# A change to a kernel

A Trainium2 kernel in Tile for eight cores. Each change is traced through the code before it is run; then its result is given, and at the end why.

## The inputs

From the reference program:

~~~python
D_MODEL = 1024
BATCH = 1
SEQ = 1024
DEPTH = 1
CHUNK = 64
Q_BLOCK = 128
N_HEADS_ATTN = 8
HEAD_DIM = 64
V_HEAD_DIM = 2 * HEAD_DIM
QK_WIDTH = N_HEADS_ATTN * 2 * HEAD_DIM
ATTN_WIDTH = N_HEADS_ATTN * V_HEAD_DIM
POOL_WINDOWS = (2, 4, 8, 16)
N_POOL_GROUPS = len(POOL_WINDOWS)
POOL_WIDTH = D_MODEL
POOL_GROUP_WIDTH = POOL_WIDTH // N_POOL_GROUPS
N_BRANCHES = 2
IN_WIDTH = 2 * QK_WIDTH + ATTN_WIDTH + POOL_WIDTH + N_BRANCHES * D_MODEL
D_FF = 4 * D_MODEL
NUM_BUCKETS = 32
MAX_DISTANCE = 128
NORM_EPS = 1e-6
SUBLN_EPS = 1e-5
NEG_INF = -1e30
kernel_name = "chunk_causal_diffattn_pool_gated_hybrid"
_drawn_inputs = setup_float32
def setup_float32(seed: int = 0) -> dict:
    key = jax.random.key(0)
    ks = jax.random.split(key, 20)
    f32 = jnp.float32
    nrm = lambda k, shape, s: jax.random.normal(k, shape, f32) * s
    return {
        "x": nrm(ks[0], (BATCH, SEQ, D_MODEL), 1.0),
        "ln_mix_g": 1.0 + nrm(ks[1], (DEPTH, D_MODEL), 0.02),
        "w_in": nrm(ks[2], (DEPTH, D_MODEL, IN_WIDTH), D_MODEL ** -0.5),
        "rel_bias_table": nrm(ks[3], (NUM_BUCKETS, N_HEADS_ATTN), 0.5),
        "lambda_q1": nrm(ks[4], (DEPTH, HEAD_DIM), 0.1),
        "lambda_k1": nrm(ks[5], (DEPTH, HEAD_DIM), 0.1),
        "lambda_q2": nrm(ks[6], (DEPTH, HEAD_DIM), 0.1),
        "lambda_k2": nrm(ks[7], (DEPTH, HEAD_DIM), 0.1),
        "subln_g": 1.0 + nrm(ks[8], (DEPTH, V_HEAD_DIM), 0.02),
        "w_proj_attn": nrm(ks[9], (DEPTH, ATTN_WIDTH, D_MODEL), ATTN_WIDTH ** -0.5),
        "w_pool_grp": nrm(ks[10], (DEPTH, N_POOL_GROUPS, POOL_GROUP_WIDTH, POOL_GROUP_WIDTH), POOL_GROUP_WIDTH ** -0.5),
        "pool_scale": 1.0 + nrm(ks[11], (DEPTH, POOL_WIDTH), 0.02),
        "w_proj_pool": nrm(ks[12], (DEPTH, POOL_WIDTH, D_MODEL), POOL_WIDTH ** -0.5),
        "w_out": nrm(ks[13], (DEPTH, D_MODEL, D_MODEL), D_MODEL ** -0.5),
        "ln_mlp_g": 1.0 + nrm(ks[14], (DEPTH, D_MODEL), 0.02),
        "w_mlp_up": nrm(ks[15], (DEPTH, D_MODEL, D_FF), D_MODEL ** -0.5),
        "w_mlp_down": nrm(ks[16], (DEPTH, D_FF, D_MODEL), D_FF ** -0.5),
        "ln_final_g": 1.0 + nrm(ks[17], (D_MODEL,), 0.02),
    }
def setup_float32(seed=0):
    import zlib
    import numpy as np
    out = dict(_drawn_inputs(seed))
    spreads = {}
    factors = {'ln_mix_g': 2.938,
     'lambda_k1': 4.504,
     'lambda_q2': 4.8,
     'subln_g': 53.491,
     'pool_scale': 17.472,
     'ln_mlp_g': 10.74,
     'ln_final_g': 8.198}
    for name, (base, spread) in spreads.items():
        noise = np.random.default_rng([zlib.crc32(name.encode()), seed]).standard_normal(out[name].shape)
        drawn = base * np.exp(spread * noise) if base else spread * noise
        out[name] = __import__('jax').numpy.asarray(drawn.astype(out[name].dtype))
    for name, factor in factors.items():
        out[name] = (out[name] * factor).astype(out[name].dtype)
    return out
def setup_inputs():
    return {k: jnp.asarray(v).astype(jnp.bfloat16) for k, v in setup_float32(0).items()}
~~~

## The kernel

This version passes the check below.

~~~python
import math
import numpy as np
import ml_dtypes
from concourse import mybir, bass
from concourse.libnrt import PhysicalAddress, get_dma_mask_from_physical, logical_to_physical_core_id
from concourse.kernels.custom_comms.operand import DstId, remote_transfer
BF = mybir.dt.bfloat16
F32 = mybir.dt.float32
ALU = mybir.AluOpType
ACTF = mybir.ActivationFunctionType
AX = mybir.AxisListType
GR = [list(range(8))]
P = 128
EPS = 1e-6
SUB_EPS = 1e-5
LAM_INIT = 0.8 - 0.6 * math.exp(-0.3 * 0)
def input_shard_spec():
    c = ("core_a", "core_b", "hbm")
    return {"rel_bias_table": (None, c)}
def _bucket(rel):
    nb, max_exact = 16, 8
    out = []
    for r in rel:
        n = abs(int(r))
        b = nb if r > 0 else 0
        if n < max_exact:
            out.append(b + n)
        else:
            v = np.log(np.float32(n) / np.float32(max_exact)) / np.float32(math.log(128 / max_exact)) * np.float32(nb - max_exact)
            out.append(b + min(max_exact + int(np.float32(v)), nb - 1))
    return out
def _onehot():
    rel = [n - 255 for n in range(384)]
    m = np.zeros((32, 384), np.float32)
    for n, b in enumerate(_bucket(rel)):
        m[b, n] += 1.0
        m[15, n] -= 1.0
    return m
def _band():
    t = np.zeros((8, 128, 4, 128), np.float32)
    tp, tt = np.meshgrid(np.arange(128), np.arange(128), indexing="ij")
    eye = np.eye(128, dtype=np.float32)
    for c in range(8):
        w = (2, 4, 8, 16)[c // 2]
        inside = (tt - tp >= 0) & (tt - tp < w)
        t[c, :, 0] = inside / w - eye
        t[c, :, 1] = (tt + 128 - tp < w) / w
        first = inside / np.minimum(tt + 1, w) - eye
        hi = first.astype(ml_dtypes.bfloat16).astype(np.float32)
        t[c, :, 2] = hi
        t[c, :, 3] = first - hi
    return t.reshape(8 * 128, 512).astype(ml_dtypes.bfloat16)
def _cores(arm):
    lg = arm.logical
    me = lg % 8
    node4 = arm.node_id_4 & 1
    phys = [logical_to_physical_core_id(lg - me + r, node4, trn_type="TRN2") for r in range(8)]
    return me, phys
def _a2a(tc, cc, sem, src, dst):
    for arm in tc.SwitchCoreId([mybir.EngineType.Pool], n=256):
        me, phys = _cores(arm)
        masks = [get_dma_mask_from_physical(phys[me], phys[r]) for r in range(8)]
        taken, tr = 0, []
        for r in sorted(range(8), key=lambda r: bin(masks[r]).count("1")):
            free = masks[r] & ~taken
            eng = [e for e in range(16) if free >> e & 1][:2]
            m = sum(1 << e for e in eng)
            taken |= m
            pa = PhysicalAddress.from_phys(phys[r])
            tr.append(remote_transfer(dst_ids=[DstId(rid=pa.rid, pnc=pa.pnc)], dma_engine_mask=m,
                                      remote_sem=cc.sems[sem].sem, src=src[:, r, :], dst=dst[:, me, :]))
        cc.remote_dma_fused(tr)
    cc.wait_inc(cc.sems[sem], 16, acquire=[dst[:]])
def _send0(tc, cc, sem, src, dst, waits=(), done=()):
    for arm in tc.SwitchCoreId([mybir.EngineType.Pool], n=256):
        me, phys = _cores(arm)
        m = get_dma_mask_from_physical(phys[me], phys[0])
        eng = [e for e in range(16) if m >> e & 1][:8]
        pa = PhysicalAddress.from_phys(phys[0])
        cc.remote_dma_fused([remote_transfer(dst_ids=[DstId(rid=pa.rid, pnc=pa.pnc)],
                                             dma_engine_mask=sum(1 << e for e in eng),
                                             remote_sem=cc.sems[sem].sem, src=src, dst=dst(me))],
                            local_sem=cc.sems[-1])
        if me == 0:
            for k, t in waits:
                cc.wait_inc(cc.sems[k], 64, acquire=[t[:]])
        if done:
            cc.wait_inc(cc.sems[-1], 8 * len(done), acquire_for_writing=list(done), block_collective=True)
def kernel(tc, ins, outs):
    nc = tc.nc
    out = outs[0]
    V, S, G, T, SP = nc.vector, nc.scalar, nc.gpsimd, nc.tensor, nc.sync
    ident_d = nc.inline_tensor(np.eye(128).astype(ml_dtypes.bfloat16), name="c_ident")
    flip_d = nc.inline_tensor(np.ascontiguousarray(np.eye(128)[::-1]).astype(ml_dtypes.bfloat16), name="c_flip")
    oh_d = nc.inline_tensor(_onehot().astype(ml_dtypes.bfloat16), name="c_onehot")
    band_d = nc.inline_tensor(_band(), name="c_band")
    x_d = ins["x"][0]
    win_d = ins["w_in"][0].rearrange("(k p) (s c) -> p k s c", p=P, s=6)
    with tc.sbuf_pool(name="keep", bufs=1) as kp, \
         tc.sbuf_pool(name="wts", bufs=13) as wp, \
         tc.sbuf_pool(name="work", bufs=2) as wk, \
         tc.sbuf_pool(name="small", bufs=4) as sp4, \
         tc.psum_pool(name="ps", bufs=2) as pp, \
         nc.allow_non_contiguous_dma(reason="small strided loads"), \
         nc.allow_low_precision(reason="bf16 operands"), \
         tc.manual_schedule():
        early = tc.sbuf_pool(name="early", bufs=1, side="right")
        ep = early.__enter__()
        xt = [ep.tile([P, 1024], BF, name=f"x{i}") for i in range(8)]
        win = [ep.tile([P, 8, P], BF, name=f"win{s}") for s in range(4)]
        wg = ep.tile([P, 8, 256], BF, name="wg")
        ident = kp.tile([P, P], BF, name="ident")
        flip = kp.tile([P, P], BF, name="flip")
        g1 = kp.tile([P, 8], BF, name="g1")
        tab = kp.tile([32, 1], BF, name="tab")
        oh = ep.tile([32, 384], BF, name="oh")
        for i in range(4):
            SP.dma_start(out=xt[i][:], in_=x_d[i * P:(i + 1) * P, :])
        G.dma_start(out=ident[:], in_=ident_d[:, :])
        G.dma_start(out=tab[:], in_=ins["rel_bias_table"][:, :])
        G.dma_start(out=oh[:], in_=oh_d[:, :])
        G.dma_start(out=g1[:], in_=ins["ln_mix_g"][0].rearrange("(k p) -> p k", p=P))
        G.dma_start(out=flip[:], in_=flip_d[:, :])
        pid = SP.partition_id()
        for s in range(3):
            SP.dma_start(out=win[s][:], in_=win_d[:, :, s, bass.ds(pid * P, P)])
        for i in range(4, 8):
            SP.dma_start(out=xt[i][:], in_=x_d[i * P:(i + 1) * P, :])
        warm = wk.tile([P, 1024], BF, name="at")
        V.memset(warm[:], 0.0)
        one = kp.tile([P, 1], F32, name="one")
        V.memset(one[:], 1.0)
        S.activation(out=one[:], in_=one[:], func=ACTF.Exp)
        def heat(n, cols=512):
            wps = pp.tile([P, 512], F32, name="mm")
            for _ in range(n):
                T.matmul(out=wps[:, :cols], lhsT=warm[:, 0:P], rhs=warm[:, :cols], start=True, stop=True)
        heat(12)
        bsb = kp.tile([1, 384], BF, name="bsb")
        hank = kp.tile([P, 256], BF, name="hank")
        bv = bsb[0:1, :]
        hsrc = bass.AP(tensor=bv.tensor, offset=bv.offset, ap=[[bv.ap[0][0], 1], [1, P], [1, 256]])
        def ld_hank():
            bps = pp.tile([P, 384], F32, name="mm")
            T.matmul(out=bps[0:1, :], lhsT=tab[:], rhs=oh[:], start=True, stop=True)
            S.copy(out=bsb[:], in_=bps[0:1, :])
            SP.dma_start(out=hank[:], in_=hsrc)
        mhalf = kp.tile([P, 1], F32, name="mhalf")
        V.memset(mhalf[:], -0.5)
        qz = ep.tile([P, 2, 1024], BF, name="qz")
        V.memset(qz[64:128, 0, :], 0.0)
        V.memset(qz[0:64, 1, :], 0.0)
        hT = ep.tile([P, 8, 1024], BF, name="hT")
        kT = ep.tile([P, 1024], BF, name="kT")
        vt = ep.tile([P, 8, P], BF, name="vt")
        ut = ep.tile([P, 8, P], BF, name="ut")
        ssq = kp.tile([P, 8, 2], F32, name="ssq")
        ms = kp.tile([P, 8], F32, name="ms")
        rs = kp.tile([P, 8], F32, name="rs")
        sqa = wk.tile([P, 1024], BF, name="p0")
        sqv = wk.tile([P, 1024], BF, name="p1")
        def stats(i):
            S.activation(out=sqa[:, 0:512], in_=xt[i][:, 0:512], func=ACTF.Square, scale=1.0 / 32, accum_out=ssq[:, i, 0:1])
            V.scalar_tensor_tensor(out=sqv[:, 0:512], in0=xt[i][:, 512:1024], scalar=1.0 / 1024, in1=xt[i][:, 512:1024], op0=ALU.mult, op1=ALU.mult, accum_out=ssq[:, i, 1:2])
        def rstd(i):
            V.scalar_tensor_tensor(out=ms[:, i:i + 1], in0=ssq[:, i, 0:1], scalar=EPS, in1=ssq[:, i, 1:2], op0=ALU.add, op1=ALU.add)
            G.tensor_tensor(out=rs[:, i:i + 1], in0=ms[:, i:i + 1], in1=mhalf[:], op=ALU.pow)
        def scale_x(i):
            V.tensor_scalar(out=xt[i][:], in0=xt[i][:], scalar1=rs[:, i:i + 1], scalar2=None, op0=ALU.mult)
        def trans(i, act):
            tp = pp.tile([P, 8, P], BF, name="tp")
            for k in range(8):
                T.transpose(out=tp[:, k, :], in_=xt[i][:, k * P:(k + 1) * P], identity=ident[:])
            if act:
                S.copy(out=hT[:, :, i * P:(i + 1) * P], in_=tp[:])
            else:
                V.tensor_copy(out=hT[:, :, i * P:(i + 1) * P], in_=tp[:])
        def fold(eng, w, c, k0=0, k1=8):
            eng.tensor_tensor(out=w[:, k0:k1, :], in0=w[:, k0:k1, :], in1=g1[:, k0:k1].unsqueeze(2).to_broadcast([P, k1 - k0, c]), op=ALU.mult)
        def pj(w, n):
            ps = pp.tile([P, 512], F32, name="mm")
            for k in range(8):
                T.matmul(out=ps[:], lhsT=w[:, k, :], rhs=hT[:, k, n * 512:(n + 1) * 512], start=(k == 0), stop=(k == 7))
            return ps
        def pj_q(n):
            sl = slice(n * 512, (n + 1) * 512)
            ps = pj(win[0], n)
            S.mul(out=qz[0:64, 0, sl], in_=ps[0:64, :], mul=0.125)
            S.mul(out=qz[64:128, 1, sl], in_=ps[64:128, :], mul=0.125)
        def pj_k(n):
            ps = pj(win[1], n)
            S.copy(out=kT[:, n * 512:(n + 1) * 512], in_=ps[:])
        def pj_tok(w, dst, n):
            ps = pp.tile([P, 4, P], F32, name="mm")
            for b in range(4):
                t0 = (n * 4 + b) * P
                for k in range(8):
                    T.matmul(out=ps[:, b, :], lhsT=hT[:, k, t0:t0 + P], rhs=w[:, k, :], start=(k == 0), stop=(k == 7))
            V.tensor_copy(out=dst[:, n * 4:(n + 1) * 4, :], in_=ps[:])
        stats(0)
        rstd(0)
        stats(1)
        rstd(1)
        scale_x(0)
        stats(2)
        rstd(2)
        scale_x(1)
        stats(3)
        trans(0, True)
        heat(1)
        rstd(3)
        scale_x(2)
        trans(1, False)
        scale_x(3)
        ld_hank()
        lamv = ep.tile([P, 4, 64], BF, name="lamv")
        for j, n in enumerate(("lambda_q1", "lambda_k1", "lambda_q2", "lambda_k2")):
            SP.dma_start(out=lamv[:, j, :], in_=ins[n][0].partition_broadcast(P))
        gsub = kp.tile([P, 1], BF, name="gsub")
        SP.dma_start(out=gsub[:], in_=ins["subln_g"][0].rearrange("(p o) -> p o", o=1))
        SP.dma_start(out=win[3][:], in_=win_d[:, :, 3, bass.ds(pid * P, P)])
        SP.dma_start(out=wg[:], in_=ins["w_in"][0].rearrange("(k p) c -> p k c", p=P)[:, :, bass.ds(pid * 256 + 4096, 256)])
        band = ep.tile([P, 4, P], BF, name="band")
        SP.dma_start(out=band[:], in_=band_d[bass.ds(pid * P, P), :].rearrange("p (a t) -> p a t", a=4))
        psc = kp.tile([P, 8], BF, name="psc")
        SP.dma_start(out=psc[:], in_=ins["pool_scale"][0].rearrange("(k p) -> p k", p=P))
        gm = kp.tile([P, 8], BF, name="gm")
        SP.dma_start(out=gm[:], in_=ins["ln_mlp_g"][0].rearrange("(k p) -> p k", p=P))
        wgrp = kp.tile([P, 4, 2, 256], BF, name="wgrp")
        SP.dma_start(out=wgrp[:], in_=ins["w_pool_grp"][0].rearrange("g (h p) d -> p g h d", p=P))
        xo = kp.tile([P, 1024], BF, name="xo")
        SP.dma_start(out=xo[:], in_=x_d[bass.ds(pid * P, P), :])
        gf = kp.tile([P, 1024], BF, name="gf")
        SP.dma_start(out=gf[:], in_=ins["ln_final_g"][:].partition_broadcast(P))
        def ld_cols(ap, j):
            return ap.rearrange("(k p) c -> p k c", p=P)[:, :, j * 512:(j + 1) * 512], [8, 512]
        def ld_rows(ap, j):
            return ap.rearrange("(k p) c -> p k c", p=P)[:, j * 4:(j + 1) * 4, :], [4, 1024]
        views = ([ld_cols(ins["w_proj_pool"][0], j) for j in range(2)] + [ld_cols(ins["w_proj_attn"][0], j) for j in range(2)]
                 + [ld_cols(ins["w_out"][0], j) for j in range(2)] + [ld_cols(ins["w_mlp_up"][0], j) for j in range(8)]
                 + [ld_rows(ins["w_mlp_down"][0], j) for j in range(8)])
        big = []
        def load(upto):
            first = len(big)
            for view, shape in views[first:upto]:
                t = wp.tile([P] + shape, BF, name="big")
                if first and len(big) == first:
                    G.memset(t[:, 0, 0:2], 0.0)
                SP.dma_start(out=t[:], in_=view)
                big.append(t)
        load(6)
        fold(G, win[0], P, 0, 4)
        fold(G, win[0], P, 4, 8)
        trans(2, True)
        heat(1)
        trans(3, False)
        fold(V, win[1], P)
        fold(G, win[2], P)
        for i in (4, 5):
            stats(i)
            rstd(i)
        pj_q(0)
        scale_x(4)
        scale_x(5)
        for i in (6, 7):
            stats(i)
            rstd(i)
        pj_k(0)
        trans(4, True)
        trans(5, False)
        lt = ep.tile([P, 64], F32, name="lt")
        ls = kp.tile([P, 2], F32, name="ls")
        for j in range(2):
            V.scalar_tensor_tensor(out=lt[:], in0=lamv[:, 2 * j, :], scalar=1.0, in1=lamv[:, 2 * j + 1, :], op0=ALU.mult, op1=ALU.mult, accum_out=ls[:, j:j + 1])
        V.memset(hank[64:128, 192:256], -1e30)
        le = kp.tile([P, 2], F32, name="le")
        S.activation(out=le[:], in_=ls[:], func=ACTF.Exp)
        scale_x(6)
        scale_x(7)
        pj_tok(win[2], vt, 0)
        trans(6, True)
        trans(7, False)
        fold(G, win[3], P)
        fold(G, wg, 256)
        nlam = kp.tile([P, 1], F32, name="nlam")
        V.scalar_tensor_tensor(out=nlam[:], in0=le[:, 1:2], scalar=-LAM_INIT, in1=le[:, 0:1], op0=ALU.add, op1=ALU.subtract)
        gsubf = kp.tile([P, 1], F32, name="gsubf")
        V.tensor_scalar(out=gsubf[:], in0=gsub[:], scalar1=1.0 - LAM_INIT, scalar2=None, op0=ALU.mult)
        srcz = kp.tile([P, 8, P], BF, name="srcz")
        dstz = kp.tile([P, 8, P], BF, name="dstz")
        srcg = kp.tile([P, 8, 256], BF, name="srcg")
        dstg = kp.tile([P, 8, 256], BF, name="dstg")
        oT = kp.tile([P, 8, P], BF, name="oT")
        def half_T(w, n, evac):
            box = []
            def u0():
                box.append(pp.tile([P, 512], F32, name="mm"))
                for k in range(4):
                    T.matmul(out=box[0][:], lhsT=w[:, k, :], rhs=hT[:, k, n * 512:(n + 1) * 512], start=(k == 0), stop=False)
            def u1():
                for k in range(4, 8):
                    T.matmul(out=box[0][:], lhsT=w[:, k, :], rhs=hT[:, k, n * 512:(n + 1) * 512], start=False, stop=(k == 7))
                return lambda: evac(box[0], n)
            return [u0, u1]
        def half_tok(w, dst, n):
            box = []
            def part(b0):
                for b in (b0, b0 + 1):
                    t0 = (n * 4 + b) * P
                    for k in range(8):
                        T.matmul(out=box[0][:, b, :], lhsT=hT[:, k, t0:t0 + P], rhs=w[:, k, :], start=(k == 0), stop=(k == 7))
            def u0():
                box.append(pp.tile([P, 4, P], F32, name="mm"))
                part(0)
            def u1():
                part(2)
                return lambda: S.copy(out=dst[:, n * 4:(n + 1) * 4, :], in_=box[0][:])
            return [u0, u1]
        def ev_q(ps, n):
            sl = slice(n * 512, (n + 1) * 512)
            S.mul(out=qz[0:64, 0, sl], in_=ps[0:64, :], mul=0.125)
            S.mul(out=qz[64:128, 1, sl], in_=ps[64:128, :], mul=0.125)
        def ev_k(ps, n):
            S.copy(out=kT[:, n * 512:(n + 1) * 512], in_=ps[:])
        def ev_g(j):
            def ev(ps, n):
                S.activation(out=srcg[:, n * 4:(n + 1) * 4, j * P:(j + 1) * P], in_=ps[:].rearrange("p (b t) -> p b t", t=P), func=ACTF.Tanh, scale=0.5)
            return ev
        def pj_z(n):
            def u():
                ps = pp.tile([P, 4, P], F32, name="mm")
                for b in range(4):
                    t = n * 4 + b
                    mats = [(t, 2), (t, 3)] if t == 0 else [(t, 0), (t - 1, 1)]
                    for e, (tb, m) in enumerate(mats):
                        T.matmul(out=ps[:, b, :], lhsT=ut[:, tb, :], rhs=band[:, m, :], start=(e == 0), stop=(e == 1))
                return lambda: S.copy(out=srcz[:, n * 4:(n + 1) * 4, :], in_=ps[:])
            return [u]
        zz = kp.tile([P, 8, P], BF, name="zz")
        def grp(h):
            def u():
                ps = pp.tile([P, 4, P], F32, name="mm")
                for q in range(4):
                    g, d = 2 * h + q // 2, q % 2
                    for e in range(2):
                        T.matmul(out=ps[:, q, :], lhsT=wgrp[:, g, e, d * P:(d + 1) * P], rhs=dstz[:, 2 * g + e, :], start=(e == 0), stop=(e == 1))
                return lambda: V.tensor_tensor(out=zz[:, 4 * h:4 * h + 4, :], in0=ps[:], in1=psc[:, 4 * h:4 * h + 4].unsqueeze(2).to_broadcast([P, 4, P]), op=ALU.mult)
            return [u]
        def gated(dst, h, ps, r0):
            V.scalar_tensor_tensor(out=dst.rearrange("p (a j) t -> p a (j t)", j=2), in0=dstg[:, r0 + 2 * h:r0 + 2 + 2 * h, :], scalar=1.0,
                                   in1=ps[:].rearrange("p (a j) t -> p a (j t)", j=2), op0=ALU.add, op1=ALU.mult)
        pmx = {}
        def half_P(h):
            def u0():
                pmx[h] = pp.tile([P, 4, P], F32, name="mm")
                proj_half(big[h], zz, pmx[h], 0, 2)
            def u1():
                proj_half(big[h], zz, pmx[h], 2, 4)
            return [u0, u1]
        def proj_half(w, rhs, ps, b0=0, b1=4):
            for b in range(b0, b1):
                for k in range(8):
                    T.matmul(out=ps[:, b, :], lhsT=w[:, k, b * P:(b + 1) * P], rhs=rhs[:, k, :], start=(k == 0), stop=(k == 7))
        oR = kp.tile([P, 8, P], BF, name="oR")
        coll = tc.collective(replica_groups=GR, shared_outs=[dstz[:], dstg[:], oR[:]], sems=3)
        cc = coll.__enter__()
        st = {}
        def qk(i, c):
            L = (i + 1) * P
            if c == 0:
                st[i] = dict(nm=sp4.tile([P, 2], F32, name="nm"), l=sp4.tile([P, 2], F32, name="lsum"), p=[None, None])
            s = st[i]
            sp = pp.tile([P, 1024], F32, name="S")
            b0 = max(0, (i - 1) * P)
            for n0 in range(0, L, 512):
                n1 = min(n0 + 512, L)
                lo, hi = max(n0, b0), n1
                has_b = hi > lo
                T.matmul(out=sp[:, n0:n1], lhsT=qz[:, c, i * P:(i + 1) * P], rhs=kT[:, n0:n1], start=True, stop=not has_b)
                if has_b:
                    h0 = lo - (i - 1) * P
                    T.matmul(out=sp[:, lo:hi], lhsT=flip[:], rhs=hank[:, h0:h0 + hi - lo], start=False, stop=True)
            V.tensor_reduce(out=s["nm"][:, c:c + 1], in_=sp[:, :L], op=ALU.max, axis=AX.X, negate=True)
            s["p"][c] = pt = wk.tile([P, 1024], BF, name=f"p{c}")
            def ex():
                S.activation(out=pt[:, :L], in_=sp[:, :L], func=ACTF.Exp, bias=s["nm"][:, c:c + 1], accum_out=s["l"][:, c:c + 1])
            return ex
        def combine(i):
            s, L = st[i], (i + 1) * P
            r1 = sp4.tile([P, 1], F32, name="r1")
            V.reciprocal(out=r1[:], in_=s["l"][:, 1:2])
            sc = sp4.tile([P, 1], F32, name="sc")
            V.scalar_tensor_tensor(out=sc[:], in0=r1[:], scalar=nlam[:], in1=s["l"][:, 0:1], op0=ALU.mult, op1=ALU.mult)
            s["a"] = at = wk.tile([P, 1024], BF, name="at")
            V.scalar_tensor_tensor(out=at[:, :L], in0=s["p"][1][:, :L], scalar=sc[:], in1=s["p"][0][:, :L], op0=ALU.mult, op1=ALU.add)
        def turn(i):
            s = st[i]
            tp = pp.tile([P, 8, P], BF, name="tp")
            for j in range(i + 1):
                T.transpose(out=tp[:, j, :], in_=s["a"][:, j * P:(j + 1) * P], identity=ident[:])
            s["aT"] = aT = wk.tile([P, 8, P], BF, name="aT")
            S.copy(out=aT[:, :i + 1, :], in_=tp[:, :i + 1, :])
        def pv(i):
            s = st[i]
            op = pp.tile([P, P], F32, name="tp")
            for j in range(i + 1):
                T.matmul(out=op[:], lhsT=s["aT"][:, j, :], rhs=vt[:, j, :], start=(j == 0), stop=(j == i))
            s["oss"] = oss = sp4.tile([P, 1], F32, name="oss")
            oj = wk.tile([P, P], BF, name="oj")
            S.activation(out=oj[:], in_=op[:], func=ACTF.Square, accum_out=oss[:])
            s["op"] = op
        def onrm(i):
            s, oss = st[i], st[i]["oss"]
            e2 = sp4.tile([P, 1], F32, name="e2")
            V.tensor_scalar(out=e2[:], in0=s["l"][:, 0:1], scalar1=s["l"][:, 0:1], scalar2=SUB_EPS, op0=ALU.mult, op1=ALU.mult)
            om = sp4.tile([P, 1], F32, name="om")
            V.scalar_tensor_tensor(out=om[:], in0=oss[:], scalar=1.0 / P, in1=e2[:], op0=ALU.mult, op1=ALU.add)
            orr = sp4.tile([P, 1], F32, name="orr")
            G.tensor_tensor(out=orr[:], in0=om[:], in1=mhalf[:], op=ALU.pow)
            s["orr"] = orr
        def onorm(i):
            s = st[i]
            s["on"] = on = sp4.tile([P, P], BF, name="on")
            V.tensor_scalar(out=on[:], in0=s["op"][:], scalar1=s["orr"][:], scalar2=None, op0=ALU.mult)
        def oturn(i):
            s = st[i]
            tp2 = pp.tile([P, P], BF, name="tp")
            T.transpose(out=tp2[:], in_=s["on"][:], identity=ident[:])
            S.mul(out=oT[:, i, :], in_=tp2[:], mul=gsubf[:])
        units = (half_T(win[0], 1, ev_q) + half_T(win[1], 1, ev_k) + half_tok(win[2], vt, 1) + half_tok(win[3], ut, 0) + half_tok(win[3], ut, 1)
                 + pj_z(0) + pj_z(1) + half_T(wg[:, :, 0:P], 0, ev_g(0)) + half_T(wg[:, :, 0:P], 1, ev_g(0))
                 + half_T(wg[:, :, P:2 * P], 0, ev_g(1)) + half_T(wg[:, :, P:2 * P], 1, ev_g(1)))
        units2 = grp(0) + grp(1) + half_P(0) + half_P(1)
        plan = {0: (2, 1), 1: (2, 1), 2: (2, 1), 3: (2, 1), 7: (2, 1), 6: (2, 1), 5: (0, 2)}
        def fill(n):
            ev = []
            for _ in range(n):
                e = units.pop(0)()
                if e:
                    ev.append(e)
            return ev
        order = (0, 1, 2, 3, 7, 6, 5, 4)
        qk(0, 0)()
        qk(0, 1)()
        for pos, i in enumerate(order[:7]):
            n = order[pos + 1]
            prev = order[pos - 1] if pos > 0 else None
            prev2 = order[pos - 2] if pos > 1 else None
            combine(i)
            qk(n, 0)()
            ev = fill(plan[i][0])
            if prev2 is not None:
                onorm(prev2)
            ex1 = qk(n, 1)
            if prev2 is not None:
                oturn(prev2)
            turn(i)
            for e in ev:
                e()
            if prev is not None:
                pv(prev)
            ex1()
            if i == 7:
                _a2a(tc, cc, 0, srcz, dstz)
                load(11)
            ev = fill(plan[i][1])
            if prev is not None:
                onrm(prev)
            for e in ev:
                e()
            if i == 5:
                _a2a(tc, cc, 1, srcg, dstg)
                load(13)
        assert not units
        combine(4)
        onorm(6)
        oturn(6)
        turn(4)
        pv(5)
        for u in units2[0:2]:
            u()()
        onrm(5)
        pv(4)
        units2[2]()
        onorm(5)
        onrm(4)
        oturn(5)
        units2[3]()
        early.__exit__(None, None, None)
        lpool = tc.sbuf_pool(name="late", bufs=1, side="right", reuse_waits="tile")
        lp = lpool.__enter__()
        m1 = lp.tile([P, 8, P], F32, name="m1")
        onorm(4)
        oturn(4)
        _a2a(tc, cc, 2, oT, oR)
        coll.__exit__(None, None, None)
        load(22)
        units2[4]()
        units2[5]()
        gated(m1[:, 0:4, :], 0, pmx[0], 4)
        gated(m1[:, 4:8, :], 1, pmx[1], 4)
        hps = pp.tile([P, 512], F32, name="S")
        for _ in range(8):
            T.matmul(out=hps[:], lhsT=ident[:], rhs=zz[:, 0:4, :], start=True, stop=True)
        m2 = lp.tile([P, 8, P], F32, name="m2")
        mT = lp.tile([P, 8, P], BF, name="mT")
        for h in range(2):
            hs = slice(4 * h, 4 * h + 4)
            ps = pp.tile([P, 4, P], F32, name="mm")
            proj_half(big[2 + h], oR, ps)
            gated(m2[:, hs, :], h, ps, 0)
            V.tensor_tensor(out=mT[:, hs, :], in0=m2[:, hs, :], in1=m1[:, hs, :], op=ALU.add)
        x2 = lp.tile([P, 1024], F32, name="x2")
        x2b = lp.tile([P, 1024], BF, name="x2b")
        ss2 = kp.tile([P, 2], F32, name="ss2")
        h2T = lp.tile([P, 8, P], BF, name="h2T")
        sj = lp.tile([P, 1024], BF, name="sj")
        xp = [pp.tile([P, 512], F32, name="S") for _ in range(2)]
        for h in range(2):
            for k in range(4):
                T.matmul(out=xp[h][:], lhsT=mT[:, k, :], rhs=big[4 + h][:, k, :], start=(k == 0), stop=False)
        for h in range(2):
            for k in range(4, 8):
                T.matmul(out=xp[h][:], lhsT=mT[:, k, :], rhs=big[4 + h][:, k, :], start=False, stop=(k == 7))
        for h in range(2):
            hs = slice(h * 512, (h + 1) * 512)
            V.scalar_tensor_tensor(out=x2b[:, hs], in0=xp[h][:], scalar=0.5, in1=xo[:, hs], op0=ALU.mult, op1=ALU.add)
        for h in range(2):
            tp = pp.tile([P, 4, P], BF, name="tp")
            for k in range(4):
                T.transpose(out=tp[:, k, :], in_=x2b[:, (4 * h + k) * P:(4 * h + k + 1) * P], identity=ident[:])
            V.tensor_tensor(out=h2T[:, 4 * h:4 * h + 4, :], in0=tp[:], in1=gm[:, 4 * h:4 * h + 4].unsqueeze(2).to_broadcast([P, 4, P]), op=ALU.mult)
        for h in range(2):
            hs = slice(h * 512, (h + 1) * 512)
            V.scalar_tensor_tensor(out=x2[:, hs], in0=xp[h][:], scalar=0.5, in1=xo[:, hs], op0=ALU.mult, op1=ALU.add)
        actT = lp.tile([P, 32, P], BF, name="actT")
        def up(f, ps, k0, k1):
            for b in range(4):
                for k in range(k0, k1):
                    T.matmul(out=ps[:, b, :], lhsT=big[6 + f][:, k, b * P:(b + 1) * P], rhs=h2T[:, k, :], start=(k == 0 and b == 0), stop=(k == 7), skip_group_check=True)
        def act(f, ps):
            rl = wk.tile([P, 4, P], F32, name="p0")
            S.activation(out=rl[:], in_=ps[:], func=ACTF.Relu)
            V.tensor_tensor(out=actT[:, f * 4:f * 4 + 4, :], in0=rl[:], in1=rl[:], op=ALU.mult)
        ups = [pp.tile([P, 4, P], F32, name="mm") for _ in range(2)]
        for f in range(2):
            up(f, ups[f], 0, 4)
        for f in range(2):
            up(f, ups[f], 4, 8)
            act(f, ups[f])
        for h in range(2):
            hs = slice(h * 512, (h + 1) * 512)
            S.activation(out=sj[:, hs], in_=x2[:, hs], func=ACTF.Square, accum_out=ss2[:, h:h + 1])
        sm = kp.tile([P, 1], F32, name="sm")
        V.tensor_tensor(out=sm[:], in0=ss2[:, 0:1], in1=ss2[:, 1:2], op=ALU.add)
        sm2 = kp.tile([P, 1], F32, name="sm2")
        V.tensor_scalar(out=sm2[:], in0=sm[:], scalar1=1.0 / 1024, scalar2=EPS, op0=ALU.mult, op1=ALU.add)
        r2 = kp.tile([P, 1], F32, name="r2")
        V.reciprocal(out=r2[:], in_=sm2[:])
        for f in range(2, 8):
            ps = pp.tile([P, 4, P], F32, name="mm")
            up(f, ps, 0, 8)
            act(f, ps)
        fin = lp.tile([P, 8, 1024], BF, name="fin")
        G.memset(fin[:], 0.0)
        rr = lp.tile([P, 8, 1], F32, name="rr")
        G.memset(rr[:], 0.0)
        yd = [pp.tile([P, 512], F32, name="S") for _ in range(2)]
        yl = pp.tile([P, 256], F32, name="mm")
        pieces = [(yd[0][:], 0, 512), (yd[1][:, 0:256], 512, 768), (yl[:], 768, 1024)]
        def down(fb, p):
            acc, c0, c1 = pieces[p]
            T.matmul(out=acc, lhsT=actT[:, fb, :], rhs=big[14 + fb // 4][:, fb % 4, c0:c1], start=(fb == 0), stop=(fb == 31))
        for fb in range(16):
            for p in range(3):
                down(fb, p)
        for p in range(3):
            for fb in range(16, 32):
                down(fb, p)
        x3 = lp.tile([P, 1024], F32, name="x3")
        x3g = lp.tile([P, 1024], BF, name="x3g")
        ss3 = kp.tile([P, 4], F32, name="ss3")
        sm3 = kp.tile([P, 1], F32, name="sm3")
        sm4 = kp.tile([P, 1], F32, name="sm4")
        r3 = kp.tile([P, 1], F32, name="r3")
        with tc.collective(replica_groups=GR, shared_outs=[fin[:], rr[:]], sems=5) as cc:
            for p, (acc, c0, c1) in enumerate(pieces):
                V.scalar_tensor_tensor(out=x3[:, c0:c1], in0=acc, scalar=r2[:], in1=x2[:, c0:c1], op0=ALU.mult, op1=ALU.add)
                S.activation(out=sj[:, c0:c1], in_=x3[:, c0:c1], func=ACTF.Square, scale=1.0 / 32, accum_out=ss3[:, p:p + 1])
                V.tensor_tensor(out=x3g[:, c0:c1], in0=x3[:, c0:c1], in1=gf[:, c0:c1], op=ALU.mult)
                if p == 1:
                    V.scalar_tensor_tensor(out=sm3[:], in0=ss3[:, 0:1], scalar=EPS, in1=ss3[:, 1:2], op0=ALU.add, op1=ALU.add)
                _send0(tc, cc, p, x3g[:, c0:c1], lambda me, c0=c0, c1=c1: fin[:, me, c0:c1])
            V.tensor_tensor(out=sm4[:], in0=sm3[:], in1=ss3[:, 2:3], op=ALU.add)
            G.tensor_tensor(out=r3[:], in0=sm4[:], in1=mhalf[:], op=ALU.pow)
            _send0(tc, cc, 3, r3[:], lambda me: rr[:, me, :], [(0, fin), (1, fin), (2, fin), (3, rr)],
                   [x3g[:, 0:512], x3g[:, 512:768], x3g[:, 768:1024], r3[:]])
        for r in range(8):
            V.tensor_scalar(out=fin[:, r, :], in0=fin[:, r, :], scalar1=rr[:, r, :], scalar2=None, op0=ALU.mult)
            SP.dma_start(out=out[0][r * P:(r + 1) * P, :], in_=fin[:, r, :])
        lpool.__exit__(None, None, None)
~~~

## The check

Each version is built for the chip and then run in the instruction-level simulator with its race detector on. The run must end, and the outputs must be finite and agree with the reference within bounds. A version can fail by a data race, a semaphore race, a deadlock, NaN or inf, wrong values, a read of memory that it has not written, or a refusal by the build. The simulator fills memory that was never written with NaN and refuses most reads of bytes that still belong to an earlier tile. Tile gives a tile its slot at its first write; tiles of one tag take their slots in the order in which the code first writes them, while other ready work may be reordered; a deadlock over slots is found when the kernel is built.

## Change 1, to the kernel above

~~~diff
--- before.py
+++ after.py
@@ -278,8 +278,6 @@
         scale_x(6)
         scale_x(7)
         pj_tok(win[2], vt, 0)
-        trans(6, True)
-        trans(7, False)
         fold(G, win[3], P)
         fold(G, wg, 256)
         nlam = kp.tile([P, 1], F32, name="nlam")
@@ -428,10 +426,11 @@
             T.transpose(out=tp2[:], in_=s["on"][:], identity=ident[:])
             S.mul(out=oT[:, i, :], in_=tp2[:], mul=gsubf[:])
         units = (half_T(win[0], 1, ev_q) + half_T(win[1], 1, ev_k) + half_tok(win[2], vt, 1) + half_tok(win[3], ut, 0) + half_tok(win[3], ut, 1)
-                 + pj_z(0) + pj_z(1) + half_T(wg[:, :, 0:P], 0, ev_g(0)) + half_T(wg[:, :, 0:P], 1, ev_g(0))
+                 + half_T(wg[:, :, 0:P], 0, ev_g(0)) + pj_z(0) + pj_z(1) + half_T(wg[:, :, 0:P], 1, ev_g(0))
                  + half_T(wg[:, :, P:2 * P], 0, ev_g(1)) + half_T(wg[:, :, P:2 * P], 1, ev_g(1)))
-        units2 = grp(0) + grp(1) + half_P(0) + half_P(1)
-        plan = {0: (2, 1), 1: (2, 1), 2: (2, 1), 3: (2, 1), 7: (2, 1), 6: (2, 1), 5: (0, 2)}
+        units += grp(0) + grp(1)
+        units2 = half_P(0) + half_P(1)
+        plan = {0: (2, 1), 1: (2, 1), 2: (2, 1), 3: (2, 1), 7: (2, 2), 6: (2, 1), 5: (1, 2)}
         def fill(n):
             ev = []
             for _ in range(n):
@@ -442,18 +441,21 @@
         order = (0, 1, 2, 3, 7, 6, 5, 4)
         qk(0, 0)()
         qk(0, 1)()
+        trans(6, True)
+        trans(7, False)
         for pos, i in enumerate(order[:7]):
             n = order[pos + 1]
             prev = order[pos - 1] if pos > 0 else None
             prev2 = order[pos - 2] if pos > 1 else None
-            combine(i)
-            qk(n, 0)()
-            ev = fill(plan[i][0])
             if prev2 is not None:
                 onorm(prev2)
-            ex1 = qk(n, 1)
+            combine(i)
+            ex0 = qk(n, 0)
             if prev2 is not None:
                 oturn(prev2)
+            ex0()
+            ev = fill(plan[i][0])
+            ex1 = qk(n, 1)
             turn(i)
             for e in ev:
                 e()
@@ -466,26 +468,24 @@
             ev = fill(plan[i][1])
             if prev is not None:
                 onrm(prev)
+            if i == 5:
+                _a2a(tc, cc, 1, srcg, dstg)
+                load(12)
             for e in ev:
                 e()
-            if i == 5:
-                _a2a(tc, cc, 1, srcg, dstg)
-                load(13)
         assert not units
+        onorm(6)
         combine(4)
-        onorm(6)
         oturn(6)
         turn(4)
         pv(5)
-        for u in units2[0:2]:
-            u()()
+        units2[0]()
         onrm(5)
         pv(4)
-        units2[2]()
         onorm(5)
         onrm(4)
+        units2[1]()
         oturn(5)
-        units2[3]()
         early.__exit__(None, None, None)
         lpool = tc.sbuf_pool(name="late", bufs=1, side="right", reuse_waits="tile")
         lp = lpool.__enter__()
@@ -495,8 +495,8 @@
         _a2a(tc, cc, 2, oT, oR)
         coll.__exit__(None, None, None)
         load(22)
-        units2[4]()
-        units2[5]()
+        units2[2]()
+        units2[3]()
         gated(m1[:, 0:4, :], 0, pmx[0], 4)
         gated(m1[:, 4:8, :], 1, pmx[1], 4)
         hps = pp.tile([P, 512], F32, name="S")
~~~

### Trace

**Step 1. Hunks in order.**
- Hunk 1 removes `trans(6, True)` and `trans(7, False)` after `pj_tok(win[2], vt, 0)`: tag `tp`, `hT` columns 768–1023.
- Hunk 2 moves the first `wg` half_T ahead of `pj_z(0)`, appends both `grp` to `units`, shrinks `units2` to the four half_P units, and sets `plan[7]=(2, 2)`, `plan[5]=(1, 2)`.
- Hunk 3 puts the two transposes after `qk(0, 1)()`. In the loop, `onorm(prev2)` goes first, `oturn(prev2)` between `qk(n, 0)` and its exponential, and `fill` after `ex0()`.
- Hunk 4 issues `_a2a(..., 1, srcg, dstg)` and a `load(12)` before the second evacuations of i=5, and reorders the tail.
- Hunk 5 renumbers the last half_P calls.

**Step 2. Moved transposes.** Does anything read `hT` columns 768–1023 before they are written? The code left between the two places projects only n=0: `pj_tok(win[2], vt, 0)` takes t0 = 0, 128, 256, 384. `qk(0, c)` reads `qz` and `kT` columns 0–127, from `pj_q(0)` and `pj_k(0)`. The first n=1 reader is unit 0, in `fill(plan[0][0])`, after both transposes in the code, so it depends on their copies. Their input comes from `scale_x(6)` and `scale_x(7)`, which stay where they were. No other `tp` tile is written between `trans(5)` and `trans(6)`, so the slot sequence is unchanged. `V.tensor_copy` of trans(7) now stands behind the two `tensor_reduce` of qk(0); those need only matmuls issued earlier on TensorE. Nothing waits backwards.

**Step 3. Counting units.** Indices: q 0–1, k 2–3, vt 4–5, ut0 6–7, ut1 8–9, gate(0, n=0) 10–11, z0 12, z1 13, gate(0, n=1) 14–15, gate(1, n=0) 16–17, gate(1, n=1) 18–19, grp 20–21: 22 in all. The plan takes 3·4 + 4 + 3 + 3 = 22, so `assert not units` holds.

Trips: i=0 runs 0,1 | 2; i=1 runs 3,4 | 5; i=2 runs 6,7 | 8; i=3 runs 9,10 | 11; i=7 runs 12,13 | 14,15; i=6 runs 16,17 | 18; i=5 runs 19 | 20,21.

**Step 4. Is each source complete before its send?** `srcz`: z0 and z1 return copies that `for e in ev: e()` issues after `turn(7)`, ahead of `_a2a(tc, cc, 0, srcz, dstz)`. They read `ut`; unit 7 is evacuated at i=2 and unit 9 in the first list of i=3, so all eight blocks are written.

`srcg` is the sharper question, because its send now precedes an evacuation loop. The four quarters are written by units 11 (second list, i=3), 15 (second list, i=7), 17 (first list, i=6) and 19 (first list, i=5, after `turn(5)`). The list still pending at the send holds only units 20 and 21, whose lambdas write `zz`. No `srcg` write follows the send.

**Step 5. `grp` inside the loop.** It reads `dstz`. The wait `cc.wait_inc(cc.sems[sem], 16, acquire=[dst[:]])` for semaphore 0 was issued at i=7, two trips earlier, and acquires that tile. `wgrp` and `psc` were loaded near the start. Could TensorE waiting on `dstz` create a ring between cores? Sending `srcz` requires that core's z units, already ahead on every engine, and no data from another core, so all cores send before any has to receive `dstz`. Send 1 needs unit 19, earlier on TensorE than `grp`. Thus no cycle.

**Step 6. `mm` slots, two.** The tiles alternate: q A, k B, vt A, ut0 B, ut1 A, gate00 B, z0 A, z1 B, gate01 A, gate10 B, gate11 A, grp0 B, grp1 A, pmx[0] B, pmx[1] A.

At i=3, ut1 (A) and gate00 (B) are both open; z0 needs A, evacuated in i=3's first list. z1 needs B, evacuated in its second. gate01 needs A, copied before its fill. At i=5, grp0 needs gate10's slot, evacuated at i=6, and grp1 needs gate11's, evacuated after `turn(5)`. `units2[0]()` opens pmx[0] after the `zz` multiplies are issued on VectorE. pmx[1] needs grp1 evacuated, which also holds. Both pmx tiles stay until `gated`, and no third `mm` comes between. One bank each, with accesses tracked per tile.

**Step 7. `tp` slots, two.** Each trip still opens tp2(prev2), tp(i), op(prev) in that order. At i=7 the preceding pair is tp(3) and op(2). tp2(2) takes tp(3)'s slot, freed by the aT copy; tp(7) takes op(2)'s, freed by `onorm(2)`, now first in the trip; op(3) takes tp2(2)'s, freed by `S.mul` into `oT`. Tail: tp2(6), tp(4), op(5), op(4), tp2(5), tp2(4). op(4) needs tp(4) copied, done in `turn(4)`; tp2(5) needs `onorm(5)`, earlier; tp2(4) needs `onorm(4)`, earlier. All release before they are needed.

**Step 8. Engine order in the loop.** `onorm(prev2)` reads `orr`, produced by `onrm` in the preceding trip through a GpSimd pow. At i=7 that pow follows `_a2a` 0 on the same queue, so VectorE at i=6 stalls on `onorm(3)` until the exchange ends. Does the exchange wait on that VectorE work? Step 5 says it does not. On ScalarE, `oturn`'s `S.mul` now precedes `ex0`; it waits for TensorE's transpose, which waits for `onorm`. The transpose sits behind qk(n, 0) matmuls, whose `S` slot was freed by the exponential of (i, 0). qk(n, 1) needs the slot of (i, 1), freed by `ex1()` of the preceding trip.

`p0` of n reuses the slot of the tile two back, read by an earlier `combine`. `sp4` tags have four slots, and `lsum` lives about three trips. These fit.

**Step 9. Loads.** `load(12)` adds index 11 with its GpSimd memset into a never used slot; `load(22)` starts at index 12, also a fresh slot, so its memset needs no release. Index 13 takes big[0]'s slot, read by half_P(0), already issued. Index 14 takes big[1]'s slot, although half_P(1) comes later in the code: the DMA waits for TensorE, and half_P(1) needs nothing of that DMA. Indices 2 to 8 are released by projections and MLP matmuls that use tiles loaded earlier. SP has no other work until the outputs, so its queue cannot close a ring.

**Step 10. Pool exit and tail.** After `early.__exit__`, units2[2] and units2[3] read `big[1]` and `zz`; `onorm(4)` and `oturn(4)` use `sp4`, PSUM and `kp` tiles. No early tile is touched. half_P's two units run as u0 then u1 for each h, and u0 creates `pmx[h]` before u1 reads it. They return None, and the new calls have a single pair of parentheses.

**Step 11. Weighing.** No operand kind, shape or pool size changes. The riskiest access is the send of `srcg` ahead of pending evacuations, closed by unit 19 falling in `fill(plan[5][0])`, with its `e()` before the send. Next is `grp` reading `dstz`, closed by the acquire at i=7. The forecast is that the version passes.

Verdict before the run: it passes the check (chance of passing: 91 in 100).

### Result

The version passed the check.

## Why change 1 passed

A near version deadlocked:

~~~text
concourse.bass_interp.DeadlockException: Deadlock detected!
Tile mm_762 (needed by I-763, InstMatmult from kernel.py::297) is waiting for a slot of tag 'mm' (without tag= or offset=, a tile's tag is its name) of pool 'ps' (bufs=2); all of that tag's slots are held by mm_744, mm_753.
If the tiles on a line above must be live at the same time, raise bufs= for their tag or give some of them another tag.
Core 0, ins I-764, InstMatmult from kernel.py::297 deadlocked waiting for instruction I-763, InstMatmult from kernel.py::297 to start in instruction I-764
[cut]
~~~

From that version to this one:

~~~diff
--- before.py
+++ after.py
@@ -431,5 +431,5 @@
         units += grp(0) + grp(1)
         units2 = half_P(0) + half_P(1)
-        plan = {0: (2, 1), 1: (2, 1), 2: (2, 1), 3: (2, 1), 7: (3, 1), 6: (2, 1), 5: (1, 2)}
+        plan = {0: (2, 1), 1: (2, 1), 2: (2, 1), 3: (2, 1), 7: (2, 2), 6: (2, 1), 5: (1, 2)}
         def fill(n):
             ev = []
~~~

The tightest place is the two-slot tag `mm` during trip i=7. With `7: (2, 2)`, the first `fill` runs `pj_z(0)` and `pj_z(1)`, which take both slots, and stops. Their copies into `srcz` are issued after `turn(7)` in `for e in ev: e()`. Only then does the second `fill` run `half_T(wg[:, :, 0:P], 1, ev_g(0))`, whose tile takes the slot that the first copy frees.

The near version has `7: (3, 1)`, so the third unit of the first `fill` opens that gate tile while both z tiles await their copies. The message fits: `mm_762` waits, `mm_744` and `mm_753` hold the slots. It prints no unit names, so reading them as the z tiles is an inference, a strong one, as only this line differs. The ring follows from the code: the gate matmul stands on TensorE ahead of `turn(7)`'s transposes, ScalarE's `aT` copy needs those transposes, and the `srcz` copies stand behind it on ScalarE.

The rule is the message's: a tile waits while all slots of its tag are held. The rest of the order comes from the code. Both plans total 22 units, so `assert not units` cannot tell them apart. The near version gives no program for a chip.

The trace in hindsight. The forecast was right, by the right cause. Step 6 decided it: "gate01 needs A, copied before its fill" is the condition that `7: (3, 1)` breaks. Step 3 supplies the split 12,13 | 14,15; its total of 22 recounts correctly.

Step 8 has a false statement: "VectorE at i=6 stalls on `onorm(3)` until the exchange ends". The `cc.wait_inc` in `_a2a` lacks `block_collective=True`, so it executes nothing and holds no engine; the pow follows only Pool's issue of the sends, and later accesses to `dstz` wait for the count of 16. The absence of a cycle still stands.

Step 2 misplaces `pj_tok(win[2], vt, 0)`: it stands ahead of both places, and no projection is left between them, so its conclusion holds.

Step 6 leaves unstated that the tiles of units 16 and 18 need the slots of units 13 and 15, both evacuated at i=7. A deadlock over slots is found when the kernel is built, so the pass settles these slot questions.

To carry over. When a change alters how many deferred-evacuation units run in one batch, count the tiles of each tag opened before the first evacuation is issued and compare with `bufs`; the total unit count does not show this.
